# Second block attention: regrouping of probability transposes and value products on the tensor engine, with the matching scalar- and vector-engine steps

A Trainium2 kernel in raw Bass, reviewed for correctness before it was run.

## The reference

~~~python
import jax, jax.numpy as jnp
from jax import lax
import numpy as np
import math
D_MODEL = 1024
BATCH = 1
SEQ = 512
DEPTH = 2
N_A_LAYERS = DEPTH // 2
N_B_LAYERS = DEPTH - N_A_LAYERS
EPS = 1e-6
CHUNK = 128
A_WIDTH = 2 * D_MODEL
A_GROUP_WIDTH = 256
A_GROUPS = A_WIDTH // A_GROUP_WIDTH
HEAD_DIM = 128
DILATED_GROUPS = ((128, 1), (512, 4), (2048, 16))
N_GROUPS = len(DILATED_GROUPS)
Q_HEADS_PER_GROUP = D_MODEL // HEAD_DIM
KV_HEADS_PER_GROUP = 2
Q_PER_KV = Q_HEADS_PER_GROUP // KV_HEADS_PER_GROUP
N_Q_HEADS = N_GROUPS * Q_HEADS_PER_GROUP
N_KV_HEADS = N_GROUPS * KV_HEADS_PER_GROUP
B_WIDTH = Q_HEADS_PER_GROUP * HEAD_DIM
BAND = 128
def rms_norm(x, g):
    xf = x.astype(jnp.float32)
    y = xf * lax.rsqrt(jnp.mean(xf * xf, axis=-1, keepdims=True) + EPS)
    return (y * g.astype(jnp.float32)).astype(x.dtype)
def ada_mod(c, w, b, n):
    h = jax.nn.silu(c) @ w + b
    return jnp.split(h[:, None, :], n, axis=-1)
def alibi_slopes():
    h = jnp.arange(1, N_Q_HEADS + 1, dtype=jnp.float32)
    return jnp.exp2(-8.0 * h / N_Q_HEADS)
def to_dilated(t, d):
    b, s = t.shape[:2]
    rest = t.shape[2:]
    span = d * BAND
    sp = -(-s // span) * span
    t = jnp.pad(t, [(0, 0), (0, sp - s)] + [(0, 0)] * len(rest))
    t = t.reshape((b, sp // d, d) + rest)
    t = jnp.swapaxes(t, 1, 2)
    return t.reshape((b, d, sp // span, BAND) + rest)
def from_dilated(t, s):
    b, d, nb = t.shape[:3]
    rest = t.shape[4:]
    t = t.reshape((b, d, nb * BAND) + rest)
    t = jnp.swapaxes(t, 1, 2)
    return t.reshape((b, nb * BAND * d) + rest)[:, :s]
def band_keys(t):
    prev = jnp.pad(t[:, :, :-1], [(0, 0), (0, 0), (1, 0)] + [(0, 0)] * 3)
    return jnp.concatenate([prev, t], axis=3)
def gmlp_layer(x, c, ada_w, ada_b, norm_g, w_in, sgu_g, w_s, b_s, w_out):
    bsz, s, _ = x.shape
    shift, scale, gate = ada_mod(c, ada_w, ada_b, 3)
    h = rms_norm(x, norm_g) * (1 + scale) + shift
    u, v, z = jnp.split(h @ w_in, 3, axis=-1)
    u = jax.nn.gelu(u)
    v = rms_norm(jax.nn.gelu(v), sgu_g)
    v = v.reshape(bsz, s // CHUNK, CHUNK, A_GROUPS, A_GROUP_WIDTH)
    w_causal = jnp.tril(w_s)
    mixed = jnp.einsum('gts,bcsge->bctge', w_causal, v) + b_s.T[None, None, :, :, None]
    y = u * mixed.reshape(bsz, s, A_WIDTH) * jax.nn.silu(z)
    return x + gate * (y @ w_out)
def shared_kv(x, c, ada_w, ada_b, norm_g, w_kv, k_norm_g):
    bsz, s, _ = x.shape
    shift, scale = ada_mod(c, ada_w, ada_b, 2)
    h = rms_norm(x, norm_g) * (1 + scale) + shift
    k, v = jnp.split(h @ w_kv, 2, axis=-1)
    k = rms_norm(k.reshape(bsz, s, N_KV_HEADS, HEAD_DIM), k_norm_g)
    v = v.reshape(bsz, s, N_KV_HEADS, HEAD_DIM)
    groups = []
    for g, (window, d) in enumerate(DILATED_GROUPS):
        hs = slice(g * KV_HEADS_PER_GROUP, (g + 1) * KV_HEADS_PER_GROUP)
        groups.append((band_keys(to_dilated(k[:, :, hs], d)),
                       band_keys(to_dilated(v[:, :, hs], d))))
    return groups
def dilated_group_attn(q, kb, vb, slopes, window, d):
    s = q.shape[1]
    ql = to_dilated(q, d)
    bsz, _, nb = ql.shape[:3]
    ql = ql.reshape(bsz, d, nb, BAND, KV_HEADS_PER_GROUP, Q_PER_KV, HEAD_DIM)
    sc = jnp.einsum('brnikgh,brnjkh->brnkgij', ql, kb, preferred_element_type=jnp.float32)
    i = jnp.arange(BAND)[:, None]
    j = jnp.arange(2 * BAND)[None, :]
    dq = BAND + i - j
    key_idx = (jnp.arange(nb)[:, None, None] - 1) * BAND + j
    valid = (dq >= 0) & (dq <= window // d) & (key_idx >= 0)
    bias = -slopes.astype(jnp.float32).reshape(KV_HEADS_PER_GROUP, Q_PER_KV)[:, :, None, None] \
        * (d * dq).astype(jnp.float32)
    sc = jnp.where(valid[:, None, None], sc + bias, -jnp.inf)
    m = jnp.max(sc, axis=-1, keepdims=True)
    p = jnp.exp(sc - m)
    l = jnp.sum(p, axis=-1, keepdims=True)
    o = jnp.einsum('brnkgij,brnjkh->brnikgh', p / l, vb.astype(jnp.float32))
    lse = jnp.moveaxis((m + jnp.log(l))[..., 0], -1, 3)
    o = from_dilated(o.reshape(bsz, d, nb, BAND, Q_HEADS_PER_GROUP, HEAD_DIM), s)
    lse = from_dilated(lse.reshape(bsz, d, nb, BAND, Q_HEADS_PER_GROUP), s)
    return o, lse
def dilated_layer(x, c, kv_groups, ada_w, ada_b, norm_g, w_in, q_norm_g, w_out):
    bsz, s, _ = x.shape
    shift, scale, gate = ada_mod(c, ada_w, ada_b, 3)
    h = rms_norm(x, norm_g) * (1 + scale) + shift
    qz = h @ w_in
    q = qz[..., :N_Q_HEADS * HEAD_DIM].reshape(bsz, s, N_Q_HEADS, HEAD_DIM)
    z = qz[..., N_Q_HEADS * HEAD_DIM:]
    q = rms_norm(q, q_norm_g) * (HEAD_DIM ** -0.5)
    slopes = alibi_slopes()
    outs, lses = [], []
    for g, (window, d) in enumerate(DILATED_GROUPS):
        hs = slice(g * Q_HEADS_PER_GROUP, (g + 1) * Q_HEADS_PER_GROUP)
        kb, vb = kv_groups[g]
        o, lse = dilated_group_attn(q[:, :, hs], kb, vb, slopes[hs], window, d)
        outs.append(o)
        lses.append(lse)
    alpha = jax.nn.softmax(jnp.stack(lses), axis=0)
    o = jnp.sum(alpha[..., None] * jnp.stack(outs), axis=0).astype(x.dtype)
    y = o.reshape(bsz, s, B_WIDTH) * jax.nn.silu(z)
    return x + gate * (y @ w_out)
def first_inputs(seed: int = 0) -> dict:
    key = jax.random.key(seed)
    ks = jax.random.split(key, 24)
    nrm = lambda k, shape, sc: jax.random.normal(k, shape, jnp.float32) * sc
    D = D_MODEL
    return {
        "x": nrm(ks[0], (BATCH, SEQ, D), 1.0),
        "c": nrm(ks[1], (BATCH, D), 1.0),
        "a_ada_w": nrm(ks[2], (N_A_LAYERS, D, 3 * D), 0.5 * D ** -0.5),
        "a_ada_b": nrm(ks[3], (N_A_LAYERS, 3 * D), 0.01),
        "a_norm_g": 1.0 + nrm(ks[4], (N_A_LAYERS, D), 0.05),
        "a_w_in": nrm(ks[5], (N_A_LAYERS, D, 3 * A_WIDTH), D ** -0.5),
        "a_sgu_g": 1.0 + nrm(ks[6], (N_A_LAYERS, A_WIDTH), 0.05),
        "a_w_spatial": nrm(ks[7], (N_A_LAYERS, A_GROUPS, CHUNK, CHUNK), 0.5 * CHUNK ** -0.5),
        "a_b_spatial": 1.0 + nrm(ks[8], (N_A_LAYERS, A_GROUPS, CHUNK), 0.01),
        "a_w_out": nrm(ks[9], (N_A_LAYERS, A_WIDTH, D), A_WIDTH ** -0.5),
        "kv_ada_w": nrm(ks[10], (D, 2 * D), 0.5 * D ** -0.5),
        "kv_ada_b": nrm(ks[11], (2 * D,), 0.01),
        "kv_norm_g": 1.0 + nrm(ks[12], (D,), 0.05),
        "w_kv": nrm(ks[13], (D, 2 * N_KV_HEADS * HEAD_DIM), D ** -0.5),
        "k_norm_g": 1.0 + nrm(ks[14], (HEAD_DIM,), 0.05),
        "b_ada_w": nrm(ks[15], (N_B_LAYERS, D, 3 * D), 0.5 * D ** -0.5),
        "b_ada_b": nrm(ks[16], (N_B_LAYERS, 3 * D), 0.01),
        "b_norm_g": 1.0 + nrm(ks[17], (N_B_LAYERS, D), 0.05),
        "b_w_in": nrm(ks[18], (N_B_LAYERS, D, N_Q_HEADS * HEAD_DIM + B_WIDTH), D ** -0.5),
        "b_q_norm_g": 1.0 + nrm(ks[19], (N_B_LAYERS, HEAD_DIM), 0.05),
        "b_w_out": nrm(ks[20], (N_B_LAYERS, B_WIDTH, D), B_WIDTH ** -0.5),
    }
def first_block(x, c, a_ada_w, a_ada_b, a_norm_g, a_w_in, a_sgu_g, a_w_spatial, a_b_spatial,
              a_w_out, kv_ada_w, kv_ada_b, kv_norm_g, w_kv, k_norm_g, b_ada_w, b_ada_b,
              b_norm_g, b_w_in, b_q_norm_g, b_w_out):
    kv_groups = None
    for layer in range(DEPTH):
        if layer < N_A_LAYERS:
            x = gmlp_layer(x, c, a_ada_w[layer], a_ada_b[layer], a_norm_g[layer], a_w_in[layer],
                           a_sgu_g[layer], a_w_spatial[layer], a_b_spatial[layer], a_w_out[layer])
        else:
            if layer == N_A_LAYERS:
                kv_groups = shared_kv(x, c, kv_ada_w, kv_ada_b, kv_norm_g, w_kv, k_norm_g)
            lb = layer - N_A_LAYERS
            x = dilated_layer(x, c, kv_groups, b_ada_w[lb], b_ada_b[lb], b_norm_g[lb], b_w_in[lb],
                              b_q_norm_g[lb], b_w_out[lb])
    return x
DEPTH_2 = 1
HEAD_DIM_2 = 64
FOX_HEADS = 8
DIFF_HEADS = 4
FOX_WIDTH = FOX_HEADS * HEAD_DIM_2
DIFF_WIDTH = DIFF_HEADS * 2 * HEAD_DIM_2
MIX_WIDTH = FOX_WIDTH + DIFF_WIDTH
IN_WIDTH = 3 * FOX_WIDTH + FOX_HEADS + 3 * DIFF_WIDTH
D_FF = ((8 * D_MODEL // 3 + 255) // 256) * 256
BLOCK_Q = 128
def _rms(x, g):
    xf = x.astype(jnp.float32)
    y = xf * lax.rsqrt(jnp.mean(xf * xf, axis=-1, keepdims=True) + EPS)
    return (y * g.astype(jnp.float32)).astype(x.dtype)
def _to_blocks(t):
    b, h, s = t.shape[:3]
    nb = s // BLOCK_Q
    t = t.reshape((b, h, nb, BLOCK_Q) + t.shape[3:])
    return jnp.moveaxis(t, 2, 0)
def _from_blocks(t):
    nb, b, h, bq, d = t.shape
    return jnp.moveaxis(t, 0, 2).reshape(b, h, nb * bq, d)
def _fox_attention(q, k, v, log_f):
    s_len = q.shape[2]
    scale = 1.0 / math.sqrt(q.shape[-1])
    cum = jnp.cumsum(log_f, axis=-1)
    key_pos = jnp.arange(s_len)
    starts = jnp.arange(s_len // BLOCK_Q) * BLOCK_Q
    def one_block(args):
        qi, ci, st = args
        s = jnp.einsum('bhqd,bhkd->bhqk', qi, k, preferred_element_type=jnp.float32) * scale
        s = s + ci[..., :, None] - cum[..., None, :]
        qpos = st + jnp.arange(BLOCK_Q)
        mask = key_pos[None, :] <= qpos[:, None]
        p = jax.nn.softmax(jnp.where(mask, s, -jnp.inf), axis=-1)
        return jnp.einsum('bhqk,bhkd->bhqd', p.astype(v.dtype), v)
    out = lax.map(one_block, (_to_blocks(q), _to_blocks(cum), starts))
    return _from_blocks(out)
def _diff_attention(q1, q2, k1, k2, v, lam, slopes):
    s_len = q1.shape[2]
    scale = 1.0 / math.sqrt(q1.shape[-1])
    key_pos = jnp.arange(s_len)
    starts = jnp.arange(s_len // BLOCK_Q) * BLOCK_Q
    def one_block(args):
        q1i, q2i, st = args
        qpos = st + jnp.arange(BLOCK_Q)
        dist = (qpos[:, None] - key_pos[None, :]).astype(jnp.float32)
        alibi = -slopes[:, None, None] * dist
        mask = dist >= 0
        s1 = jnp.einsum('bhqd,bhkd->bhqk', q1i, k1, preferred_element_type=jnp.float32) * scale + alibi
        s2 = jnp.einsum('bhqd,bhkd->bhqk', q2i, k2, preferred_element_type=jnp.float32) * scale + alibi
        p = (jax.nn.softmax(jnp.where(mask, s1, -jnp.inf), axis=-1)
             - lam * jax.nn.softmax(jnp.where(mask, s2, -jnp.inf), axis=-1))
        return jnp.einsum('bhqk,bhkd->bhqd', p.astype(v.dtype), v)
    out = lax.map(one_block, (_to_blocks(q1), _to_blocks(q2), starts))
    return _from_blocks(out)
def _modulate(x, g, shift, scale):
    return _rms(x, g) * (1.0 + scale[:, None, :]) + shift[:, None, :]
def second_inputs(seed: int = 0) -> dict:
    key = jax.random.key(seed)
    ks = jax.random.split(key, 20)
    f32 = jnp.float32
    nrm = lambda k, shape, s: jax.random.normal(k, shape, f32) * s
    d = D_MODEL
    return {
        "x": nrm(ks[0], (BATCH, SEQ, d), 1.0),
        "c": nrm(ks[1], (BATCH, d), 1.0),
        "ln1_g": 1.0 + nrm(ks[2], (DEPTH_2, d), 0.02),
        "ln2_g": 1.0 + nrm(ks[3], (DEPTH_2, d), 0.02),
        "w_ada": nrm(ks[4], (DEPTH_2, d, 6 * d), 0.5 * d ** -0.5),
        "b_ada": nrm(ks[5], (DEPTH_2, 6 * d), 0.02),
        "w_in": nrm(ks[6], (DEPTH_2, d, IN_WIDTH), d ** -0.5),
        "b_f": 1.5 + nrm(ks[7], (DEPTH_2, FOX_HEADS), 0.1),
        "fox_qk_g": 1.0 + nrm(ks[8], (DEPTH_2, 2, HEAD_DIM_2), 0.02),
        "diff_qk_g": 1.0 + nrm(ks[9], (DEPTH_2, 2, HEAD_DIM_2), 0.02),
        "diff_lam": nrm(ks[10], (DEPTH_2, 4, HEAD_DIM_2), 0.1),
        "diff_norm_g": 1.0 + nrm(ks[11], (DEPTH_2, 2 * HEAD_DIM_2), 0.02),
        "w_out": nrm(ks[12], (DEPTH_2, MIX_WIDTH, d), MIX_WIDTH ** -0.5),
        "w_gate": nrm(ks[13], (DEPTH_2, d, D_FF), d ** -0.5),
        "w_up": nrm(ks[14], (DEPTH_2, d, D_FF), d ** -0.5),
        "w_down": nrm(ks[15], (DEPTH_2, D_FF, d), D_FF ** -0.5),
    }
def second_block(x, c, ln1_g, ln2_g, w_ada, b_ada, w_in, b_f, fox_qk_g, diff_qk_g,
              diff_lam, diff_norm_g, w_out, w_gate, w_up, w_down):
    b, s, d = x.shape
    cond = jax.nn.silu(c)
    slopes = 2.0 ** (-8.0 * jnp.arange(1, DIFF_HEADS + 1, dtype=jnp.float32) / DIFF_HEADS)
    splits = np.cumsum([FOX_WIDTH, FOX_WIDTH, FOX_WIDTH, FOX_HEADS,
                        DIFF_WIDTH, DIFF_WIDTH]).tolist()
    for l in range(DEPTH_2):
        mod = cond @ w_ada[l] + b_ada[l]
        sh1, sc1, g1, sh2, sc2, g2 = jnp.split(mod, 6, axis=-1)
        h = _modulate(x, ln1_g[l], sh1, sc1)
        u = h @ w_in[l]
        fq, fk, fv, fg, dq, dk, dv = jnp.split(u, splits, axis=-1)
        heads = lambda t, n, hd: t.reshape(b, s, n, hd).transpose(0, 2, 1, 3)
        fq = _rms(heads(fq, FOX_HEADS, HEAD_DIM_2), fox_qk_g[l, 0])
        fk = _rms(heads(fk, FOX_HEADS, HEAD_DIM_2), fox_qk_g[l, 1])
        fv = heads(fv, FOX_HEADS, HEAD_DIM_2)
        log_f = jax.nn.log_sigmoid(fg.astype(jnp.float32) + b_f[l].astype(jnp.float32))
        log_f = log_f.transpose(0, 2, 1)
        fox_out = _fox_attention(fq, fk, fv, log_f)
        dq = dq.reshape(b, s, DIFF_HEADS, 2, HEAD_DIM_2).transpose(0, 2, 3, 1, 4)
        dk = dk.reshape(b, s, DIFF_HEADS, 2, HEAD_DIM_2).transpose(0, 2, 3, 1, 4)
        dq = _rms(dq, diff_qk_g[l, 0])
        dk = _rms(dk, diff_qk_g[l, 1])
        dv = heads(dv, DIFF_HEADS, 2 * HEAD_DIM_2)
        lam_init = 0.8 - 0.6 * math.exp(-0.3 * l)
        lv = diff_lam[l].astype(jnp.float32)
        lam = jnp.exp(jnp.sum(lv[0] * lv[1])) - jnp.exp(jnp.sum(lv[2] * lv[3])) + lam_init
        diff_out = _diff_attention(dq[:, :, 0], dq[:, :, 1], dk[:, :, 0], dk[:, :, 1], dv, lam, slopes)
        diff_out = _rms(diff_out, diff_norm_g[l]) * (1.0 - lam_init)
        mixed = jnp.concatenate([
            fox_out.transpose(0, 2, 1, 3).reshape(b, s, FOX_WIDTH),
            diff_out.transpose(0, 2, 1, 3).reshape(b, s, DIFF_WIDTH)], axis=-1)
        x = x + g1[:, None, :] * (mixed @ w_out[l])
        h2 = _modulate(x, ln2_g[l], sh2, sc2)
        y = (jax.nn.silu(h2 @ w_gate[l]) * (h2 @ w_up[l])) @ w_down[l]
        x = x + g2[:, None, :] * y
    return x
def setup_inputs(seed=0):
    out = dict(first_inputs(seed))
    for name, value in second_inputs(seed + 1).items():
        if name != "x":
            out[name + "_2"] = value
    return out
def reference(
    x, c, a_ada_w, a_ada_b, a_norm_g, a_w_in, a_sgu_g, a_w_spatial, a_b_spatial, a_w_out,
    kv_ada_w, kv_ada_b, kv_norm_g, w_kv, k_norm_g, b_ada_w, b_ada_b, b_norm_g, b_w_in,
    b_q_norm_g, b_w_out, c_2, ln1_g_2, ln2_g_2, w_ada_2, b_ada_2, w_in_2, b_f_2, fox_qk_g_2,
    diff_qk_g_2, diff_lam_2, diff_norm_g_2, w_out_2, w_gate_2, w_up_2, w_down_2,
):
    x = first_block(
        x, c, a_ada_w, a_ada_b, a_norm_g, a_w_in, a_sgu_g, a_w_spatial, a_b_spatial, a_w_out,
        kv_ada_w, kv_ada_b, kv_norm_g, w_kv, k_norm_g, b_ada_w, b_ada_b, b_norm_g, b_w_in,
        b_q_norm_g, b_w_out,
    )
    return second_block(
        x, c_2, ln1_g_2, ln2_g_2, w_ada_2, b_ada_2, w_in_2, b_f_2, fox_qk_g_2, diff_qk_g_2,
        diff_lam_2, diff_norm_g_2, w_out_2, w_gate_2, w_up_2, w_down_2,
    )
_drawn_inputs = setup_inputs
def setup_inputs(seed=0):
    import zlib
    import numpy as np
    out = dict(_drawn_inputs(seed))
    spreads = {}
    factors = {'a_ada_b': 8.0,
     'a_norm_g': 4.894,
     'a_sgu_g': 8.0,
     'a_b_spatial': 8.0,
     'kv_ada_b': 8.0,
     'kv_norm_g': 8.0,
     'k_norm_g': 8.0,
     'b_ada_b': 8.0,
     'b_norm_g': 8.0,
     'b_q_norm_g': 8.0,
     'ln1_g_2': 42.424,
     'ln2_g_2': 42.761,
     'b_f_2': 192.487,
     'fox_qk_g_2': 59.235,
     'diff_qk_g_2': 64.0,
     'diff_lam_2': 3.196,
     'diff_norm_g_2': 200.0}
    for name, (base, spread) in spreads.items():
        noise = np.random.default_rng([zlib.crc32(name.encode()), seed]).standard_normal(out[name].shape)
        drawn = base * np.exp(spread * noise) if base else spread * noise
        out[name] = __import__('jax').numpy.asarray(drawn.astype(out[name].dtype))
    for name, factor in factors.items():
        out[name] = (out[name] * factor).astype(out[name].dtype)
    return out
~~~

## The kernel before

This version passed the check below.

Parts that the change does not touch are left out, as marked.

~~~python
import math
import numpy as np
import concourse.bass as bass
from concourse import mybir
from concourse.alu_op_type import AluOpType as ALU
F32 = mybir.dt.float32
F32R = mybir.dt.float32r
ACT = mybir.ActivationFunctionType
AX = mybir.AxisListType.X
P = 128
TOK = 512
TB = TOK // P
DM = 1024
KT = DM // P
EPS = 1e-6
AW = 2 * DM
AT = AW // P
GROUPS = 8
QH = DM // P
NKV = 6
SLOPES_B = [2.0 ** (-8.0 * h / 24) for h in range(1, 25)]
SLOPES_D = [2.0 ** (-8.0 * h / 4) for h in range(1, 5)]
FF_GROUPS = ((0, 8, 4), (8, 8, 0), (16, 6, 0))
FF_MOST = 8
APART = 88
LAM_INIT = 0.8 - 0.6 * math.exp(0.0)
FAR = 1e30
W_V = 0
W_UZ = W_V + 8
W_OUTA = W_UZ + 16
W_KV = W_OUTA + 8
W_B = W_KV + 6
W_OUTB = W_B + 16
# ... lines 34 to 36 left out
W_DOWN = [W_GU1 + FF_GROUPS[0][2] + 4 * g for g in range(3)]
FAST = []
ROWS = [("whole", w) for w in range(W_GU1 + FF_GROUPS[0][2])]
# ... lines 40 to 44 left out
W_END = len(ROWS)
FAST_OF = [[i for i, entry in enumerate(FAST) if entry[0] == g] for g in range(3)]
ROW_OF = {entry: n for n, entry in enumerate(ROWS)}
B11, T2, P1, B21, T3, B22, T4 = range(7)
PLAIN = {B11: 0, B22: 2, B21: 3}
USED_BY = {B11: 1, T2: 6, P1: 5, B21: 2, T3: 7, B22: 3, T4: 4}
# ... lines 51 to 73 left out
PRODUCT_AT, PART_AT = product_counts(), part_counts()
MOD_COLUMNS = [("a", KT * e + kt) for kt in range(KT) for e in range(2)]
MOD_COLUMNS += [("kv", j) for j in range(16)] + [("b", j) for j in range(24)] + [("a", 16 + j) for j in range(8)]
MOD_COLUMNS += [("2", j) for j in range(48)]
NMOD = len(MOD_COLUMNS)
FIRST_MODS = 2 * KT
UP = 6
SHIFT_A, SCALE_A = 0, 1
SHIFT_KV, SCALE_KV = 16, 24
SHIFT_B, SCALE_B, GATE_B, GATE_A = 32, 40, 48, 56
SHIFT_1, SCALE_1, GATE_1, SHIFT_2, SCALE_2, GATE_2 = 64, 72, 80, 88, 96, 104
C2_UNIT = 64 - FIRST_MODS
UNITS_V, UNITS_UZ, UNITS_OUT = 4, 2, 4
FIRST_UZ_UNIT = 8 * UNITS_V
FIRST_OUT_UNIT = FIRST_UZ_UNIT + AT * UNITS_UZ
G_A, G_KV, G_B, G_LN1, G_LN2, G_SGU = 0, 8, 16, 24, 32, 40
G_K, G_QB, G_DN, G_FQ, G_FK, G_DQ, G_DK = 56, 57, 58, 59, 60, 61, 62
NVEC = 63
# ... lines 92 to 109 left out
K_ID, K_TRI, K_DIST = 0, P, 2 * P
K_MASK = K_DIST + TOK
K_SLOPE = K_MASK + P
NCONST = K_SLOPE + 24
def program(nc, d):
# ... lines 115 to 125 left out
    KB = 1024
# ... lines 127 to 172 left out
    T = [tmp0 + 2 * KB * s for s in range(9)]
# ... lines 174 to 233 left out
    cum_dram = nc.dram_tensor("cum_rows", (8, TOK), F32, kind="Internal").ap()
# ... lines 235 to 270 left out
    G = [nc.alloc_psum_tensor(f"acc{n}", [P, TOK], F32) for n in range(4)]
    T0 = nc.alloc_psum_tensor("turn0", [P, TOK], F32)
    T1 = nc.alloc_psum_tensor("turn1", [P, TOK], F32)
    NB = nc.alloc_psum_tensor("norm", [P, TOK], F32)
    AD = nc.alloc_psum_tensor("ada", [P, TOK], F32)
    FIRST_KV = (G[2], G[3], T0, T1)
    X_BANK, Y_BANK, Z_BANK = (T0, T1), (NB, AD), (G[0], G[2])
    FIRST_V = ((G[0], T0, G[1], T1), (G[2], AD, G[3], NB))
    def sem(name):
        return nc.alloc_semaphore(name)
# ... lines 281 to 335 left out
    def ge(eng, semaphore, value):
        if not isinstance(value, int) or value > 0:
            eng.wait_ge(semaphore, value)
    V_CHUNKS = (*range(2, 8), *range(W_KV + 1, W_B, 2), *(W_Q2 + 3 * t + 2 for t in range(4)))
# ... lines 340 to 355 left out
    FORMS = ((0, 0), (1, 1), (0, 1), (1, 0))
# ... lines 357 to 364 left out
    TURNS = [[(0, P), (1, 0), (1, P), (2, 0)], [(2, P), (3, 0), (3, P)]]
# ... lines 366 to 370 left out
    with block:
        @block.sync
        def _(sp):
# ... lines 374 to 392 left out
            def ada_loads(u, par):
                for e in range(UNITS_UZ):
                    k = 2 * UNITS_UZ * u + UNITS_UZ * par + e + FIRST_UZ_UNIT
                    src = ada_row(k)
                    if not (isinstance(u, int) and k < FIRST_UZ_UNIT + 2):
                        sp.wait_ge(ada_done, k - 1)
                    sp.dma_start(ada_raw[e][:, :], src).then_inc(ada_loaded[e], 16)
# ... lines 400 to 537 left out
        def _(act):
            eps_col = eps_tile[:, :]
            def to_hi(u, par, used=2048):
                act.wait_ge(w_loaded[par], 16 * u)
                if not (isinstance(u, int) and 2 * u + par == 2):
                    act.wait_ge(mm_done, 4 * u + 2 * par - 2)
                nc.scalar.activation(weights_at(u, par)[0][:, 0:used], w_raw[par][:, 0:used], ACT.Copy).then_inc(hi_done, 1)
            def rstd_start(k, total, count, whole=False):
# ... lines 546 to 550 left out
                act.wait_ge(y0_done, k + 1)
                if not whole:
                    act.wait_ge(rstd_done, k)
                nc.scalar.activation(y0_half[:, :], y0[:, :], ACT.Square, scale=math.sqrt(0.5 / count)).then_inc(half_done, 1)
# ... lines 555 to 682 left out
            def head(n, p, mho, attend, project):
# ... lines 684 to 687 left out
                def z_start():
                    act.wait_ge(mm_done, 2 * w0)
                    act.wait_ge(acc_freed, 2 * w0 - 17)
                    nc.scalar.activation(z_t[:, :], G[1][:, :], ACT.Exp, scale=-1.0).then_inc(z_exp, 1)
                    if not (isinstance(n, int) and n < 3):
                        act.wait_ge(head_out, n - 2)
                    nc.scalar.activation(z_b[1 - p][:, :], G[1][:, :], ACT.Copy).then_inc(z_freed, 1)
# ... lines 695 to 709 left out
                def squares(mi):
                    act.wait_ge(mm_done, 2 * w0 + mi + 1)
                    act.wait_ge(sum_done, k + mi)
                    square(G[mi % 2], sq_hi_q, sq[0])
                if mho is not None:
                    for c in (2, 3):
                        turn_copy(m - 1, c)
# ... lines 717 to 724 left out
                if attend:
                    exps(2)
                    exps(3)
                if mho is not None:
                    out_round(n, p, mho)
                if project:
# ... lines 731 to 765 left out
                        u, par = divmod(W_Q2 + 1, 2)
                        act.wait_ge(w_loaded[par], 16 * u)
                        act.wait_ge(mm_done, 4 * u + 2 * par - 2)
                        nc.scalar.activation(weights_at(u, par)[0][:, 0:1024], w_raw[par][:, 0:1024], ACT.Copy).then_inc(gate_hi_half, 1)
                    square_x(2, m, 2 * W_OUTB - 15 + m)
                    if m == KT - 1:
                        nc.scalar.activation(weights_at(u, par)[0][:, 1024:2048], w_raw[par][:, 1024:2048], ACT.Copy).then_inc(hi_done, 1)
                    x_round(1, m)
            rstd_start(N_X2, NB[:, :], DM, True)
            h_round(3, SHIFT_1, False, range(KT))
            act.wait_ge(bias_ready, 2)
            act.wait_ge(acc_freed, 2 * W_Q2 - 15)
            square(pre[2], sq_hi_2, sq[0], w_shift[:, 0:1])
            def head_square(mi, bank):
                k = norm2(0, mi)
                act.wait_ge(mm_done, 2 * W_Q2 + mi + 1)
                act.wait_ge(sum_done, k)
                square(bank, sq_hi_2, sq[0])
            act.wait_ge(fg_done, 1)
            nc.scalar.activation(gate_abs[:, :], T0[0:8, :], ACT.Abs, bias=bf_col[:, :]).then_inc(fgate_act, 1)
            act.wait_ge(fgate_act, 1)
            nc.scalar.activation(gate_exp[:, :], gate_abs[:, :], ACT.Exp, scale=-1.0).then_inc(fgate_act, 1)
            to_hi(*divmod(W_Q2 + 2, 2))
            rstd_start(norm2(0, 0), NB[:, :], 64, True)
            head_square(1, G[1])
            act.preload_act_table_set("natural_log")
            act.wait_ge(fgate_act, 2)
            nc.scalar.activation(gate_ln[:, :], gate_exp[:, :], ACT.Ln, bias=ones[0:8, 0:1]).then_inc(fgate_act, 1)
            act.preload_act_table_set("natural_log_exp_and_others")
            def turn2_copy(n):
                act.wait_ge(turn2_done, n + 1)
                width = (UNITS2[n % 12][1] + 1) * P
                nc.scalar.activation(pt_2[n % 3][:, 0:width], T0[:, 0:width], ACT.Copy).then_inc(pt2_done, 1)
            def fox_round(a):
                act.wait_ge(pv2_done, 12 * a + 12)
                nc.scalar.activation(m_hi[:, a, :], AD[:, :], ACT.Copy).then_inc(mhi_done, 1)
            def diff_square(a):
                k = norm_d(a)
                act.wait_ge(pv2_done, 12 * a + 10)
                act.wait_ge(sum_done, k)
                square(T1, sq_hi_2, sq[0])
            def diff_round(a):
                act.wait_ge(rstd_done, norm_d(a) + 1)
                nc.scalar.activation(m_hi[:, 4 + a, :], d_out[:, :], ACT.Copy).then_inc(mhi_done, 1)
            def spread_load():
                act.wait_ge(cum_stored, 16)
                for kind in range(2):
                    rows = cum_dram.rearrange("(a k) t -> k a t", k=2)[kind]
                    act.dma_start(c_rows[kind][:, :, :], rows.partition_broadcast(P)).then_inc(c_row_loaded, 16)
            rstd_start(norm2(0, 1), NB[:, :], 64)
            act.wait_ge(fgate_dve, 4)
            act.dma_start(cum_dram, cum[:, :]).then_inc(cum_stored, 16)
            head_square(2, G[2])
            spread_load()
            to_hi(*divmod(W_Q2 + 3, 2))
            rstd_start(norm2(0, 2), NB[:, :], 64)
            head_square(3, G[3])
            rstd_start(norm2(0, 3), NB[:, :], 64)
            for t in range(1, 5):
                w0 = W_Q2 + 3 * t
                a = t - 1
                project = t < 4
                for u in range(12):
                    n = 12 * a + u
                    if n >= 2:
                        turn2_copy(n - 2)
                    if a >= 1 and u == 0:
                        diff_square(a - 1)
                    if project and u == 8:
                        to_hi(*divmod(w0 + 3, 2))
                    kind, qb = UNITS2[u]
                    width = (qb + 1) * P
                    sets = 2 if kind == 2 else 1
                    act.wait_ge(s2_freed, 16 * a + s_reads(u)[0] + sets)
                    for e in range(sets):
                        ex = nc.scalar.activation(s_2[n % 3][:, e, 0:width], s_2[n % 3][:, e, 0:width], ACT.Exp, scale=-1.0,
                                                  bias=stat2[:, 0, n % 2, e:e + 1], accum_out=stat2[:, 1, n % 2, e:e + 1])
                    ex.then_inc(exp2_done, 1)
                    if a >= 1 and u == 2:
                        fox_round(a - 1)
                    if a >= 1 and u == (3 if project else 7):
                        diff_round(a - 1)
                    if t == 4 and u == 5:
                        to_hi(*divmod(W_OUT2 + 1, 2))
                    if project and u == 1:
                        to_hi(*divmod(w0 + 1, 2))
                    if project and u in (1, 3, 5, 7):
                        k = norm2(t, u // 2)
                        act.wait_ge(mm_done, 2 * w0 + u // 2 + 1)
                        act.wait_ge(sum_done, k)
                        square(G[u // 2 % 2], sq_hi_2, sq[0])
                    if a >= 1 and u == (0 if project else 1):
                        rstd_start(norm_d(a - 1), NB[:, :], P)
                    if project and u in (2, 4, 6, 8):
                        rstd_start(norm2(t, u // 2 - 1), NB[:, :], 64)
                    if project and u == 4:
                        to_hi(*divmod(w0 + 2, 2))
            turn2_copy(46)
            diff_square(3)
            turn2_copy(47)
            rstd_start(norm_d(3), NB[:, :], P)
            fox_round(3)
            diff_round(3)
            for c in range(4):
                if c < 3:
                    to_hi(*divmod(W_OUT2 + c + 2, 2))
                for m in (2 * c, 2 * c + 1):
                    if m == KT - 1:
                        to_hi(W_GU1 // 2, 1)
                    square_x(3, m, 2 * W_OUT2 - 15 + m)
                    x_round(2, m)
            rstd_start(N_X3, NB[:, :], DM, True)
            for kt in range(KT):
                act.wait_ge(hx_done, 8 * 4 + kt + 1)
                src, shift = hx[kt % 2][:, :], mods[:, SHIFT_2 + kt:SHIFT_2 + kt + 1]
                nc.scalar.activation(h_hi[:, kt, :], src, ACT.Identity, bias=shift).then_inc(hhi_done, 1)
                nc.scalar.activation(f_full[:, kt, :], src, ACT.Identity, bias=shift).then_inc(full_done, 1)
            act.preload_act_table_set("silu_and_others")
            def tail_hi(w, used=2048):
                n, par = ROW_OF["whole", w], w % 2
                act.wait_ge(w_loaded[par], 16 * (n // 2))
                if w in W_DOWN:
                    act.wait_ge(product_done, PRODUCT_AT[FAST_OF[W_DOWN.index(w)][-1], 2])
                elif w - 1 in W_DOWN:
                    act.wait_ge(product_done, PRODUCT_AT[FAST_OF[W_DOWN.index(w - 1)][-1], 4])
                else:
                    act.wait_ge(mm_done, 2 * w - 2)
                done = 0
                if w in W_DOWN:
                    done = used // 2
                    nc.scalar.activation(w_hi[par][:, 0:done], w_raw[par][:, 0:done], ACT.Copy).then_inc(down_hi_half, 1)
                nc.scalar.activation(w_hi[par][:, done:used], w_raw[par][:, done:used], ACT.Copy).then_inc(hi_done, 1)
            def gu_round(q, f):
                act.wait_ge(gu_done, q + 1)
                nc.scalar.activation(gu_hi[:, f, :], gu[q % 2][:, :], ACT.Copy).then_inc(guhi_done, 1)
            def whole_silu(f):
                w = W_GU1 + f
                act.wait_ge(mm_done, 2 * w + 1)
                ge(act, gu_done, f - 1)
                nc.scalar.activation(silu_g[f % 2][:, :], G[2 * (w % 2)][:, :], ACT.Silu).then_inc(silu_done, 1)
            def form_round(n):
                k, t = FORMS[n]
                act.wait_ge(form_done, (3, 1, 2, 4)[n])
# ... lines 909 to 992 left out
        def _(dve):
# ... lines 994 to 1272 left out
            def head(n, p, mh, mho, attend, project):
# ... lines 1274 to 1291 left out
                def logits(c):
                    dve.wait_ge(qk_done, 4 * m + c + 1)
                    if not (isinstance(n, int) and n == 1):
                        dve.wait_ge(turn_done, 4 * m - 1 + c // 2)
                    elif c == 2:
# ... lines 1297 to 1353 left out
                if attend:
                    for c in range(4):
                        logits(c)
                    z_bound()
                    if mho is not None:
                        head_output(n, p)
                    if project:
# ... lines 1361 to 1367 left out
                if project:
                    if not first:
                        to_lo(u0, 1)
                    q_first(0)
# ... lines 1372 to 1391 left out
                if attend:
                    for pair in ((0, 1), (2, 3)):
                        for c in pair:
                            weighed = weigh(1, c)
                        weighed.then_inc(p_ready, 1)
                    if mho is not None:
                        head_rest(n, p, mho)
                if project:
                    if not attend:
                        to_lo(u0 + 1, 0)
                    q_first(2)
# ... lines 1403 to 1464 left out
            nc.vector.tensor_tensor_scan(cum[:, :], gate_one[:, :], gate_log[:, :], 0.0, ALU.mult, ALU.add).then_inc(fgate_dve, 1)
            def fox_rest(a):
                dve.wait_ge(mhi_done, 2 * a + 1)
                nc.vector.tensor_tensor(m_lo[:, a, :], AD[:, :], f32(m_hi[:, a, :]), ALU.subtract).then_inc(mlo_done, 1)
# ... lines 1469 to 1512 left out
                a, u = divmod(n, 12)
                kind, qb = UNITS2[u]
                width = (qb + 1) * P
                sets = 2 if kind == 2 else 1
                dve.wait_ge(exp2_done, n + 1)
                i0 = 20 * a + u + sum(2 for e in UNITS2[:u] if e[0] == 2)
                nc.vector.reciprocal(stat2[:, 2, n % 2, 0:sets], stat2[:, 1, n % 2, 0:sets]).then_inc(inv2_done, 1)
                dve.wait_ge(inv2_done, i0 + 1)
                p1 = s_2[n % 3][:, 0, 0:width]
                if kind < 2:
                    nc.vector.tensor_scalar(p1, p1, stat2[:, 2, n % 2, 0:1], None, ALU.mult).then_inc(p2_ready, 1)
                else:
                    nc.vector.tensor_scalar(p1, p1, stat2[:, 2, n % 2, 0:1], None, ALU.mult).then_inc(inv2_done, 1)
                    nc.vector.tensor_tensor(lam_inv[:, 0:1], stat2[:, 2, n % 2, 1:2], neg_lam[:, :], ALU.mult).then_inc(inv2_done, 1)
                    dve.wait_ge(inv2_done, i0 + 3)
                    stt(p1, s_2[n % 3][:, 1, 0:width], lam_inv[:, 0:1], p1, ALU.mult, ALU.add).then_inc(p2_ready, 1)
            def head_normed(mi, bank):
                scale_first(norm2(0, mi), qk[0][mi][:, :], bank[:, :], gains[:, 1 + mi:2 + mi]).then_inc(acc_freed, 1)
                if mi == 2:
                    rest2(norm2(0, 3))
                newton(norm2(0, mi), 64)
                scale_last(norm2(0, mi), qk[0][mi][:, :])
            def v2_copy(t, half):
                dve.wait_ge(mm_done, 2 * (W_Q2 + 3 * t) + half + 5)
                nc.vector.tensor_copy(v_2[t % 2][:, 2 * half:2 * half + 2, :], G[half][:, :].rearrange("p (t n) -> p t n", t=2))\
                    .then_inc(acc_freed, 1)
            head_normed(1, G[1])
            rest2(norm2(0, 2))
            to_lo(*divmod(W_Q2 + 3, 2))
            head_normed(2, G[2])
            head_normed(3, G[3])
            for half in range(2):
                v2_copy(0, half)
            dve.wait_ge(c_row_loaded, 32)
            mask_rows(0)
            for t in range(1, 5):
                w0 = W_Q2 + 3 * t
                a = t - 1
                project = t < 4
                for u in range(13):
                    n = 12 * a + u
                    if not project and u == 1:
                        rest2(norm_d(a - 1))
                    if u < 12:
                        logits2(n)
                        if project and u in (4, 6, 8):
                            rest2(norm2(t, u // 2 - 1))
                        if n >= 1:
                            weights2(n - 1)
                    if project and a >= 1 and u == 0:
                        rest2(norm_d(a - 1))
                    if project and u == 2:
                        rest2(norm2(t, 0))
                    if project and u == 10:
                        dve.wait_ge(s2_freed, 16 * a + s_reads(10)[0])
                        nc.vector.tensor_scalar(consts[:, K_DIST:K_DIST + TOK], consts[:, K_DIST:K_DIST + TOK], SLOPES_D[t] / SLOPES_D[a], None,
                                                ALU.mult).then_inc(dist_scaled, 1)
                        mask_rows(t)
                    if project and u in (2, 12):
                        to_lo(*divmod(w0 + (1 if u == 2 else 3), 2))
                    if a >= 1 and u == (1 if project else 2):
                        diff_first(a - 1)
                    if a >= 1 and u == (1 if project else 5):
                        diff_last(a - 1)
                    if a >= 1 and u == (4 if project else 8):
                        diff_rest(a - 1)
                    if project and u in (3, 5, 7, 9):
                        mi = u // 2 - 1
                        kn, tile = norm2(t, mi), qk[t % 2][mi][:, :]
                        scale_first(kn, tile, G[mi % 2][:, :], gains[:, 1 + mi:2 + mi]).then_inc(acc_freed, 1)
                        newton(kn, 64)
                        scale_last(kn, tile)
                    if project and u == 6:
                        to_lo(*divmod(w0 + 2, 2))
                    if a >= 1 and u == 3:
                        fox_rest(a - 1)
                    if project and u in (10, 12):
                        v2_copy(t, u // 2 - 5)
            to_lo_half(*divmod(W_OUT2 + 1, 2), 0).then_inc(lo_half_done, 1)
            weights2(47)
            to_lo_half(*divmod(W_OUT2 + 1, 2), 1).then_inc(lo_done, 1)
            rest2(norm_d(3))
            diff_first(3)
            diff_last(3)
            fox_rest(3)
            diff_rest(3)
            gain(4, SCALE_2, G_LN2, 2)
            shift_split(2, SHIFT_2)
            for c in range(4):
                w = W_OUT2 + c
                for half in range(2):
                    update_x(2 * c + half, G[2 * (w % 2) + half][:, :], GATE_1, 2 * w + half + 1, 1)
                    if half == 0 and c > 0:
                        x_rest(2, 2 * c - 1)
                if c < 3:
                    to_lo(*divmod(w + 2, 2))
                    x_rest(2, 2 * c)
            x_rest(2, KT - 2)
            to_lo(W_GU1 // 2, 1)
            x_rest(2, KT - 1)
            x_norm(N_X3, 4, 2)
            h_split(4, SHIFT_2, False, full=True)
            def gu_rest(q, f):
                dve.wait_ge(guhi_done, q + 1)
                nc.vector.tensor_tensor(gu_lo[:, f, :], gu[q % 2][:, :], f32(gu_hi[:, f, :]), ALU.subtract).then_inc(gulo_done, 1)
            def whole_gate_up(f):
                w = W_GU1 + f
                dve.wait_ge(silu_done, f + 1)
                dve.wait_ge(mm_done, 2 * w + 2)
                nc.vector.tensor_tensor(gu[f % 2][:, :], silu_g[f % 2][:, :], G[2 * (w % 2) + 1][:, :], ALU.mult).then_inc(gu_done, 1)
                gu_rest(f, f)
            def tail_lo(w, used=2048):
                par, done = w % 2, 0
                if w in W_DOWN:
                    done = used // 2
                    dve.wait_ge(down_hi_half, W_DOWN.index(w) + 1)
                    nc.vector.tensor_tensor(w_lo[par][:, 0:done], w_raw[par][:, 0:done], f32(w_hi[par][:, 0:done]), ALU.subtract)\
                        .then_inc(down_lo_half, 1)
                dve.wait_ge(hi_done, w - 1)
                nc.vector.tensor_tensor(w_lo[par][:, done:used], w_raw[par][:, done:used], f32(w_hi[par][:, done:used]), ALU.subtract)\
                    .then_inc(lo_done, 1)
            def forms():
                dve.wait_ge(full_done, KT)
                a11, a12, a21, a22 = [quarter(f_full, k, t) for t, k in ((0, 0), (0, 1), (1, 0), (1, 1))]
                nc.vector.tensor_tensor(a22, a22, a21, ALU.subtract).then_inc(form_done, 1)
                nc.vector.tensor_tensor(a21, a11, a21, ALU.subtract).then_inc(form_done, 1)
                dve.wait_ge(form_done, 2)
                stt(a11, a11, -1.0, a22, ALU.mult, ALU.subtract).then_inc(form_done, 1)
                dve.wait_ge(form_done, 3)
                stt(a12, a11, -1.0, a12, ALU.mult, ALU.subtract).then_inc(form_done, 1)
            def form_rest(n):
                k, t = FORMS[n]
                dve.wait_ge(form_hi_done, n + 1)
                nc.vector.tensor_tensor(quarter(f_lo, k, t), quarter(f_full, k, t), f32(quarter(f_hi, k, t)), ALU.subtract).then_inc(form_lo_done, 1)
            def two_sums(i):
                n = FAST[i][2]
                dve.wait_ge(w_loaded[n % 2], 16 * (n // 2))
                if i > 0:
                    dve.wait_ge(part_lo_done, PART_AT[i - 1, T3])
# ... lines 1652 to 1757 left out
        def _(pe):
# ... lines 1759 to 1956 left out
            def head(n, p, attend, project, prior):
# ... lines 1958 to 1961 left out
                def piece(mi):
# ... lines 1963 to 1970 left out
                    first = isinstance(n, int) and n == 0
                    if not attend:
                        parts = (range(4), range(4, 6), range(6, KT)) if mi == 0 else (range(3), range(3, KT))
                    elif mi == 1 and not prior:
                        parts = (range(2), range(2, 4), range(4, KT))
                    else:
                        parts = (range(4), range(4, KT))
                    for i, kts in enumerate(parts):
# ... lines 1979 to 1982 left out
                        if mi > 0 and i == len(parts) - 2:
                            squares(mi - 1)
                        if attend and not prior and i == 0:
                            if mi == 0:
                                scores(2)
# ... lines 1988 to 1993 left out
                def scores(c):
                    if c == 0:
                        pe.wait_ge(rstd_done, k)
                    if not (isinstance(n, int) and n == 1 and c < 2):
                        pe.wait_ge(s_freed, 4 * m + c - 1)
                    bank = G[2 + c % 2]
# ... lines 2000 to 2043 left out
                if attend:
# ... lines 2045 to 2049 left out
                    turn(3)
                if not project:
                    early_output(1, (3,), 7)
                    early_output(0, (3,), 7)
# ... lines 2054 to 2085 left out
            def output(w0, hi, lo_kt, lo_made, rest, early, between=None):
                late = tuple(kt for kt in range(KT) if kt not in early)
                for c, kts in ((1, early), *((0, (kt,)) for kt in rest), (1, late), (2, range(KT)), (3, range(KT))):
                    w = w0 + c
# ... lines 2090 to 2095 left out
                    for half in range(2):
# ... lines 2097 to 2103 left out
                        else:
                            last = columns(G[2 * (w % 2) + half][:, :], w % 2, half, KT, hi, lo_kt, kts)
                        if kts is not early and KT - 1 in kts:
                            last.then_inc(mm_done, 1)
            pe.wait_ge(s_freed, 4 * QH)
# ... lines 2109 to 2121 left out
            def scores2(n):
# ... lines 2123 to 2127 left out
                for e in range(2):
                    if 16 * a + before + e >= 2:
                        pe.wait_ge(s2_freed, 16 * a + before + e - 1)
                    half = slice(64 * e, 64 * e + 64)
                    score = mm(G[2 + e][:, 0:(qb + 1) * P], qk[a % 2][kind][half, P * qb:P * qb + P], qk[a % 2][kind + 1][half, 0:(qb + 1) * P],
                               True, True)
                    if kind == 0 or e == 1:
                        score.then_inc(qk2_done, 1)
            def turn2(n):
                pe.wait_ge(p2_ready, n + 1)
                ge(pe, pt2_done, n)
                for b in range(UNITS2[n % 12][1] + 1):
                    turned = nc.tensor.transpose(T0[:, P * b:P * b + P], s_2[n % 3][:, 0, P * b:P * b + P], ident)
                turned.then_inc(turn2_done, 1)
            def values2(n):
                a, u = divmod(n, 12)
                kind, qb = UNITS2[u]
                if kind == 0:
                    return
                pe.wait_ge(pt2_done, n + 1)
                if u == 2:
                    ge(pe, mlo_done, 2 * a - 1)
                if u == 0:
                    pe.wait_ge(acc_freed, 2 * (W_Q2 + 3 * a) - 10)
                    if a > 0:
                        pe.wait_ge(diff_freed, a)
                q = slice(P * qb, P * qb + P)
                for b in range(qb + 1):
                    s = slice(P * b, P * b + P)
                    if kind == 2:
                        last = mm(T1[:, q], v_2[a % 2][:, b, P:2 * P], pt_2[n % 3][:, s], b == 0, b == qb)
                    else:
                        for e in range(2):
                            half = slice(64 * e, 64 * e + 64)
                            last = mm(AD[half, q], v_2[a % 2][:, b, half], pt_2[(n - 1 + e) % 3][:, s], b == 0, b == qb)
                last.then_inc(pv2_done, 1 if kind == 2 else 2)
            def m_lo_of(kt):
                return m_lo[:, kt, :]
            for mi in (2, 3):
                pe.wait_ge(lo_done, W_Q2)
                for kt in range(KT):
                    last = columns(G[mi][:, :], (W_Q2 + 1) % 2, mi % 2, KT, h_hi, h_lo_of, (kt,))
                    if kt == 1:
                        head_squares(norm2(0, mi - 2), half_r)
                last.then_inc(mm_done, 1)
            pe.wait_ge(lo_done, W_Q2 + 1)
            for mi in (4, 5):
                pe.wait_ge(acc_freed, 2 * W_Q2 + mi - 19)
                for tb in range(2):
                    if (mi, tb) == (5, 0):
                        rows(G[1][:, 0:256], W_Q2 % 2, 2, 0, 256, range(4))
                        head_squares(norm2(0, 3), half_r)
                        last = rows(G[1][:, 0:256], W_Q2 % 2, 2, 0, 256, range(4, KT))
                    else:
                        last = rows(G[mi % 2][:, 256 * tb:256 * tb + 256], W_Q2 % 2, 2 * (mi - 4) + tb, 0, 256)
                    if (mi, tb) == (4, 0):
                        head_squares(norm2(0, 2), half_r)
                last.then_inc(mm_done, 1)
            for t in range(1, 5):
                w0 = W_Q2 + 3 * t
                a = t - 1
                project = t < 4
                for u in range(12):
                    n = 12 * a + u
                    if u == 0:
                        pe.wait_ge(acc_freed, 2 * w0 - 18)
                        pe.wait_ge(rstd_done, norm2(a, 3) + 1)
                    if project or u < 2:
                        scores2(n)
                    if n >= 2:
                        turn2(n - 2)
                    if not project and u in (2, 5, 6, 8, 9):
                        scores2(n + 1)
                    if n >= 3:
                        values2(n - 3)
                    if not project and u == 3:
                        scores2(n + 1)
                    if project:
                        mi, w = u // 2, w0 + u // 4
                        par = w % 2
                        if u % 4 == 0:
                            pe.wait_ge(lo_done, w - 1)
                        if u == 10 or (u % 2 == 0 and mi < 5):
                            pe.wait_ge(acc_freed, 2 * w0 + mi - 17)
                        for part in range(2):
                            if mi < 4:
                                kt0 = 4 * (u % 2) + 2 * part
                                last = columns(G[mi % 2][:, :], par, mi % 2, KT, h_hi, h_lo_of, (kt0, kt0 + 1))
                            else:
                                last = rows(G[mi % 2][:, 256 * (u % 2):256 * (u % 2) + 256], par, u - 8, 0, 256, range(4 * part, 4 * part + 4))
                        if u % 2 == 1:
                            last.then_inc(mm_done, 1)
                        if u in (2, 4, 6, 8):
                            head_squares(norm2(t, u // 2 - 1), half_r)
                    if t == 4:
                        half = u % 2
                        if u < 2:
                            pe.wait_ge(lo_done, W_OUT2 - 1)
                            pe.wait_ge(acc_freed, 2 * W_OUT2 + half - 17)
                        pe.wait_ge(mlo_done, (4, 4, 4, 4, 5, 6)[u // 2])
                        columns(G[half][:, :], W_OUT2 % 2, half, KT, m_hi, m_lo_of, ((0, 4, 1, 5, 2, 6)[u // 2],))
                    if a >= 1 and u == (0 if project else 1):
                        head_squares(norm_d(a - 1), ones_r)
            turn2(46)
            values2(45)
            turn2(47)
            def last_values():
                head_squares(norm_d(3), ones_r)
                values2(47)
            pe.wait_ge(s2_freed, 64)
            output(W_OUT2, m_hi, m_lo_of, mlo_done, (3, 7), (0, 1, 4, 5), last_values)
            def gu_lo_of(kt):
                return gu_lo[:, kt, :]
            raw_chunk(2, W_GU1, 2, xg_hi, xg_lo_of, 2 * W_GU1 - 19, 3, N_X3)
            chunk_ready(W_GU1 // 2, 1)
            for half in range(2):
                pe.wait_ge(acc_freed, 2 * W_GU1 + half - 17)
            for kt in range(KT):
                h_ready(4, kt)
                for half in range(2):
                    last = columns(G[2 + half][:, :], 1, half, KT, h_hi, h_lo_of, (kt,))
                    if kt == KT - 1:
                        last.then_inc(mm_done, 1)
            for f in range(2, FF_GROUPS[0][2]):
                w = W_GU1 + f
                chunk_ready(*divmod(w, 2))
                for half in range(2):
                    if f == 2:
                        pe.wait_ge(acc_freed, 2 * w + half - 19)
                    else:
                        pe.wait_ge(gu_done, f - 1)
                    columns(G[2 * (w % 2) + half][:, :], w % 2, half, KT, h_hi, h_lo_of).then_inc(mm_done, 1)
            def product(i, j, out, h, k, t, start, stop):
                pe.wait_ge(part_lo_done, PART_AT[i, j])
                wh, wl = [slot_of(tiles, j).rearrange("p (k n) -> p k n", k=4) for tiles in (fast_hi, fast_lo)]
                a_hi, a_lo = quarter(h[0], k, t), quarter(h[1], k, t)
                for n in range(4):
                    for m, (w_part, a_part) in enumerate(((wh, a_hi), (wh, a_lo), (wl, a_hi))):
                        last = nc.tensor.matmul(out, w_part[:, n, :], a_part[:, n, :], start=start and n + m == 0, stop=stop and n + m == 5,
                                                skip_group_check=not start)
                last.then_inc(product_done, 1)
            def x_bank(i):
# ... lines 2270 to 2344 left out
INPUTS = ["c", "c_2", "a_b_spatial", "diff_lam_2", "b_f_2"]
# ... lines 2346 to 2409 left out
def kernel(**inputs):
# ... lines 2411 to 2414 left out
    d = {n[3:]: nc.dram_tensor(n, a.shape, mybir.dt.from_np(a.dtype), kind="ExternalInput").ap() for n, a in arrays.items()}
    d["out"] = nc.dram_tensor("out", (P, KT, TOK), F32, kind="ExternalOutput").ap()
# ... lines 2417 to 2420 left out
~~~

## The change

During the three passes in which attention overlaps the next projection, the transpose of each differential unit and the value product of the fox pair before it move from the third step of every triple to the start of the next triple. The tensor engine then runs two transposes and two value products close together at the start of a triple, and the third step holds projection work only. The scalar engine makes two probability copies at the start of a triple and none at its third step. The split of the previous fox output moves one step later on the scalar and vector engines to follow its producer, and the last pass keeps its old schedule.

~~~diff
--- before.py
+++ after.py
@@ -826,9 +826,11 @@
                 a = t - 1
                 project = t < 4
                 for u in range(12):
                     n = 12 * a + u
-                    if n >= 2:
+                    if 0 < n <= 36 and u % 3 == 0:
+                        turn2_copy(n - 3)
+                    if n >= 2 and not (project and u % 3 == 2):
                         turn2_copy(n - 2)
                     if a >= 1 and u == 0:
                         diff_square(a - 1)
                     if project and u == 8:
@@ -840,9 +842,9 @@
                     for e in range(sets):
                         ex = nc.scalar.activation(s_2[n % 3][:, e, 0:width], s_2[n % 3][:, e, 0:width], ACT.Exp, scale=-1.0,
                                                   bias=stat2[:, 0, n % 2, e:e + 1], accum_out=stat2[:, 1, n % 2, e:e + 1])
                     ex.then_inc(exp2_done, 1)
-                    if a >= 1 and u == 2:
+                    if a >= 1 and u == (3 if project else 2):
                         fox_round(a - 1)
                     if a >= 1 and u == (3 if project else 7):
                         diff_round(a - 1)
                     if t == 4 and u == 5:
@@ -1573,8 +1575,10 @@
                     if a >= 1 and u == (1 if project else 2):
                         diff_first(a - 1)
                     if a >= 1 and u == (1 if project else 5):
                         diff_last(a - 1)
+                    if a >= 1 and project and u == 4:
+                        fox_rest(a - 1)
                     if a >= 1 and u == (4 if project else 8):
                         diff_rest(a - 1)
                     if project and u in (3, 5, 7, 9):
                         mi = u // 2 - 1
@@ -1583,9 +1587,9 @@
                         newton(kn, 64)
                         scale_last(kn, tile)
                     if project and u == 6:
                         to_lo(*divmod(w0 + 2, 2))
-                    if a >= 1 and u == 3:
+                    if a >= 1 and not project and u == 3:
                         fox_rest(a - 1)
                     if project and u in (10, 12):
                         v2_copy(t, u // 2 - 5)
             to_lo_half(*divmod(W_OUT2 + 1, 2), 0).then_inc(lo_half_done, 1)
@@ -2191,15 +2195,20 @@
                     n = 12 * a + u
                     if u == 0:
                         pe.wait_ge(acc_freed, 2 * w0 - 18)
                         pe.wait_ge(rstd_done, norm2(a, 3) + 1)
+                    joined = n <= 36 and u % 3 == 0
+                    if joined and n > 0:
+                        turn2(n - 3)
+                        if n > 3:
+                            values2(n - 4)
                     if project or u < 2:
                         scores2(n)
-                    if n >= 2:
+                    if n >= 2 and not (project and u % 3 == 2):
                         turn2(n - 2)
                     if not project and u in (2, 5, 6, 8, 9):
                         scores2(n + 1)
-                    if n >= 3:
+                    if n >= 3 and not (project and u % 3 == 2):
                         values2(n - 3)
                     if not project and u == 3:
                         scores2(n + 1)
                     if project:
~~~

## The check

The check is the build for the chip, then a run in the instruction-level simulator with its race detector on. The run must end, and the outputs must be finite and agree with the reference within bounds. The ways it can end:

A. it passes
B. a data race: two accesses to the same memory (SBUF, PSUM or DRAM) that nothing orders, a PSUM bank conflict among them
C. a semaphore race: a wait that different increments can meet, or an increment or clear that is not ordered with a wait and can change what the wait sees
D. deadlock or hang: instructions wait on each other for ever, whether the build finds the cycle, the simulator stops, or the run times out
E. NaN or inf turns up in an output or on the way
F. wrong values: finite, but they differ from the reference by more than the check allows
G. a read of memory that was never written or still holds another tile's data, or an access out of bounds
H. the build refuses the kernel: no space, an operand or instruction that the hardware rules do not allow, or a check of the builder such as low-precision accumulation
I. the chip stops the program with an error

## The review, before the run

Unit order first. In the last pass `scores2` runs for u = 0, 1, 3, 4, 6, 7, 9, 10, so u%3==2 is kind 1. `values2` reads `pt_2[(n - 1 + e) % 3]`, so u%3==1 is kind 0 and u%3==0 is kind 2.

**Coverage.** The joined branch runs `turn2` for 0, 3, …, 33. The ordinary branch runs 1, 2, 4, 5, …, 31, 32, then 34 to 45, and the tail runs 46 and 47. Each runs once and in rising order. `values2(n - 4)` supplies 2, 5, …, 32, exactly those skipped, and `n > 3` excludes only −1. At n=36 the work skipped at n=35 (turn 33, values 32) is picked up, and nothing is skipped after that. The scalar engine uses the same conditions, so `turn2_done` and `pt2_done` keep their meaning by index.

**T0.** `turn2(n)` waits for `pt2_done` ≥ n. With two turns in one step, turn n−2 waits for copy n−3. The scalar engine issues that copy first in the same step, and it needs only turn n−3. There is no cycle and no overlap in the bank.

**pt_2, three slots.** Copy n follows turn n, so the old readers must precede turn n on the tensor engine.
- Kind 0: the reader of slot n−3 is values n−2. Step n+2 runs turn n−1, values n−2, scores n+2, turn n. This is the tightest place, and the order is right.
- Kind 1: values n−3 runs at step n+1, turn n at n+2.
- Kind 2: values n−3 runs at step n, turn n at n+3.

**s_2, three slots.** The body of `logits2` is left out. Before the change, scores n always followed turn n−3 for kinds 0 and 2. It still does, because the joined turn stands ahead of `scores2(n)`. For kind 1, turn n−3 still runs at step n−1. An explicit wait on `turn2_done` or `pt2_done` there would also be met without a cycle. This unseen wait deserves the least trust.

**AD.** For a = 1 and 2, values 12a−1 now runs at u=3 and brings `pv2_done` to 12a. `fox_round` moves to u=3, behind an exp whose scores follow that product. `fox_rest` moves to u=4 and waits for `mhi_done`. The next AD write, values 12a+2, waits for `mlo_done` ≥ 2a−1 and now runs at u=6. Reaching DVE u=4 needs only tensor-engine steps up to 4, so that wait is met. No two engines hold the bank together, the case the Trainium skill's PSUM page reports as a collision error.

**mhi_done and mlo_done.** At u=3 `fox_round` precedes `diff_round`, and at u=4 `fox_rest` precedes `diff_rest`. Odd counts still mean fox. The last-pass thresholds (4, 4, 4, 4, 5, 6) keep their meaning. One engine increments each semaphore.

**T1.** `diff_square(a-1)` needs `pv2_done` 12(a−1)+10, which values 12a−3 supplies at u=0 as before. The copies it needs precede `diff_square` on the scalar engine. Values 12a stays at u=3 and waits for `diff_freed`.

**Pass boundary.** Turn 12a−3 now stands behind the u=0 waits on `acc_freed` and `rstd_done`. Both come from DVE u=9 of the previous pass, which needs turns only up to 12a−6. The remaining DVE steps of that pass need turn 12a−4 at most, which runs at u=10.

**Projection waits.** At u=2, 5, 8 and 11 the tensor engine runs projection without a turn. Its `lo_done`, `acc_freed` and square-sum waits depend on no deferred turn. At u=8 `acc_freed` needs DVE u=7, which needs turn 12a+4, from u=6.

**Other buffers.** `v_2[t % 2]` is rewritten from u=10, long after its last reader at u=3. `qk`, `stat2`, `d_out` and the score banks keep their order. PSUM groups in T1 and AD open and close within one call.

**Numerics.** Operations, operands and accumulation order are unchanged, as are shapes and dtypes.

Chances: A 92%, B 3%, C 1%, D 2%, E 0.3%, F 0.7%, G 0.5%, H 0.3%, I 0.2%.
Forecast: A.

## The result

The version passed the check. It also gave the right result on a Trainium2 chip.

## An earlier try

An earlier version of this change failed with a data race:

~~~text
PsumBankConflict: PSUM bank conflict (core 0): PE WRITE(ada) and the earlier DVE READ(ada) both use PSUM bank 7, partitions 0-31, and nothing orders them: the earlier instruction is DVE instruction #1039 and engine PE is only synchronized with DVE instructions through #1038. Two engines may not access one 2048-byte PSUM bank within the same 32-partition quadrant at the same time, reads included and whether or not their bytes overlap (here partitions 0-127 on DVE and 0-63 on PE): the bank is one single-ported RAM per partition and the hardware does not arbitrate. On trn2 the NEFF runs to completion and NRT reports TRAINIUM_NC_ERROR_TYPE_PSUM_COLLISION (NRT_EXEC_COMPLETED_WITH_ERR, code 1004), a colliding read can return corrupted data and a colliding Activation or DVE write is mostly dropped; measured for every pairing of a PE write, an Activation read or write and a DVE read or write in one block, clean across quadrants and across banks. Order the two with a semaphore wait, or put them on different banks. (neuron-cc's scheduler fences such pairs, in a pass concourse does not run; Tile serializes the accesses to each PSUM bank.)
[cut]
~~~

From that version to this one:

~~~diff
--- before.py
+++ after.py
@@ -1570,29 +1570,31 @@
                         nc.vector.tensor_scalar(consts[:, K_DIST:K_DIST + TOK], consts[:, K_DIST:K_DIST + TOK], SLOPES_D[t] / SLOPES_D[a], None,
                                                 ALU.mult).then_inc(dist_scaled, 1)
                         mask_rows(t)
                     if project and u in (2, 12):
                         to_lo(*divmod(w0 + (1 if u == 2 else 3), 2))
                     if a >= 1 and u == (1 if project else 2):
                         diff_first(a - 1)
                     if a >= 1 and u == (1 if project else 5):
                         diff_last(a - 1)
+                    if a >= 1 and project and u == 4:
+                        fox_rest(a - 1)
                     if a >= 1 and u == (4 if project else 8):
                         diff_rest(a - 1)
                     if project and u in (3, 5, 7, 9):
                         mi = u // 2 - 1
                         kn, tile = norm2(t, mi), qk[t % 2][mi][:, :]
                         scale_first(kn, tile, G[mi % 2][:, :], gains[:, 1 + mi:2 + mi]).then_inc(acc_freed, 1)
                         newton(kn, 64)
                         scale_last(kn, tile)
                     if project and u == 6:
                         to_lo(*divmod(w0 + 2, 2))
-                    if a >= 1 and u == (4 if project else 3):
+                    if a >= 1 and not project and u == 3:
                         fox_rest(a - 1)
                     if project and u in (10, 12):
                         v2_copy(t, u // 2 - 5)
             to_lo_half(*divmod(W_OUT2 + 1, 2), 0).then_inc(lo_half_done, 1)
             weights2(47)
             to_lo_half(*divmod(W_OUT2 + 1, 2), 1).then_inc(lo_done, 1)
             rest2(norm_d(3))
             diff_first(3)
             diff_last(3)
~~~

## Which parts matter

Each of these was run through the same check:

- the change without its part at lines 830 to 830 (from `if n >= 2:`) of the kernel before: passed the check
- the change without its part at lines 844 to 844 (from `if a >= 1 and u == 2:`) of the kernel before: passed the check
- the change without its part at lines 1577 to 1577 (from `if a >= 1 and u == (4 if project else 8):`) of the kernel before: deadlocked ("DeadlockException: Deadlock detected! / simulate(): machine quiescent with 27 timeline(s) still parked — deadlock: /   core 0 I-10795: parked on DeviceAcquire { device: Engine { engine: PE, component: WAIT_STAGE }, role: OTHER, parts: DeviceParts { mask: 65535, mode: 0 } }")

## Why

The riskiest place is the PSUM bank `AD`. The orders on it rest on counts that two kinds of work share.

**AD and mlo_done.** `values2` writes `AD` for kind 1. Before its first such write of a pass it runs `ge(pe, mlo_done, 2 * a - 1)`. `fox_rest(a - 1)` must have finished reading `AD` by then. The last-pass thresholds fit one increment of `mlo_done` per `fox_rest` and one per `diff_rest`, so 2a−2 stand before the pair. The wait therefore takes whichever of the two comes first. In this version, at u=4 the vector engine meets `if a >= 1 and project and u == 4:` ahead of `diff_rest`, so the count 2a−1 means that the fox read is over.

The earlier try had `fox_rest` in the same step, but after `diff_rest`. The total was the same, yet `diff_rest` supplied 2a−1. The tool reported `PE WRITE(ada) and the earlier DVE READ(ada)`, with the read at #1039 and the tensor engine synchronized through #1038. Partitions 0-63 fit the first half in `values2`, and 0-127 fit `AD[:, :]` in `fox_rest`. The repair moved only this call, so the two runs decide the cause. That #1038 is `diff_rest`'s increment is inferred, since its body is left out.

**The run without the part at 1577.** There `fox_rest` is gone from t=2 and t=3, because the later call asks for `not project`. At t=2, `diff_rest(0)` brings `mlo_done` to 1, which meets the wait for a=1. At t=3, `diff_rest(1)` brings it to 2. The waiter is `values2(26)`, reached at n=30 (u=6) through `values2(n - 4)`, and it needs 3. In code order the missing supplier, `fox_rest(1)`, would stand earlier, at u=4 of the same pass. No later increment can run while the tensor engine stands there. The deadlock message names only a parked PE, so this place is counted out, not shown.

**mhi_done.** At u=3 the scalar engine runs `fox_round` and then `diff_round`, so 2a−1 means the fox copy. The run without the part at 844 leaves `fox_round` at u=2 and passes. The scalar engine then waits earlier for `values2(12a-1)`, which the tensor engine runs at u=3 ahead of `scores2`. That product needs nothing from the scalar engine beyond u=2's exp. The move is therefore not needed for correctness. Swapping the two rounds at u=3 was not run.

**T0 and pt_2.** Turns and copies each keep rising index order, so `ge(pe, pt2_done, n)` still guards `T0`. The run without the part at 830 passes too: with the old placement the scalar engine makes the same copies in the same order. The tightest slot is that of a kind 0 unit n. Its old copy is read by `values2(n-2)`, which the joined branch issues at step n+2 before `turn2(n)`, and copy n waits for that turn. Running the joined branch after the ordinary `turn2(n - 2)` would break both orders; not run.

**Coverage.** Joined turns run 0, 3, …, 33, the two calls after the loop run 46 and 47, and the ordinary branch runs the rest. `n <= 36` picks up turn 33 and product 32 after the last skipped step. A bound of 35 would lose them; not run.

**Not settled.** What guards `s_2` inside `logits2` is left out. The joined turn stands before `scores2(n)`, which keeps the old relation, and the race detector found nothing. Whether that position is needed was not run. No run shows whether the regrouping saves time.

## On a chip

The result states that the kernel also gave the right values on a Trainium2 chip. The Trainium skill's PSUM page says that two engines on one bank and quadrant are not arbitrated, and that near the edge of the overlap readers can get wrong data without an error, so a correct chip run alone would not have cleared `AD`; the order through `pv2_done`, `mhi_done` and `mlo_done`, with the race detector's clean run, is the evidence for it. Nothing shown gives a time on the chip.

## The review in hindsight

The forecast of A was right. The deciding step was "At u=3 `fox_round` precedes `diff_round`, and at u=4 `fox_rest` precedes `diff_rest`. Odd counts still mean fox." The order of `fox_rest` before `diff_rest` is the property the earlier try lacked when it failed on bank `ada`.

The coverage count (0, 3, …, 33 joined, 46 and 47 in the tail, the rest ordinary) and the slot order for kind 0 also hold as written.

One weakness is real but small. The review gave least trust to the unseen wait in `logits2`, while the printed code held a sharper danger. `fox_rest` and `diff_rest` now share a step and a semaphore in the projecting passes, and their order within that step decides whether the wait on `mlo_done` covers the vector engine's read of `AD`. The review checked that order but did not say what the reverse order would do. It also did not say that each of the two moves on the scalar engine was optional on its own, which two runs with one part left out show; leaving out both was not run.

## What to carry to other kernels

When one semaphore counts two kinds of work by equal increments, a threshold short of their total names a particular piece of work only while the increments come in a fixed order. If a change brings both kinds into the same loop step, read their order inside that step, because the totals stay correct when the order is wrong. For a PSUM bank, find the increment that actually meets the writer's wait and check that it follows the last read of that bank. When a call is split by a condition, check that each call made before is still made exactly once: the run with one branch left out deadlocked.
